# A change to a kernel

A Trainium2 kernel in Tile. Each change is traced through the code before it is run; then its result is given, and at the end why.

## The inputs

From the reference program:

~~~python
D_MODEL = 1024
BATCH = 1
SEQ = 512
DEPTH = 1
DEC_BATCH = 8
DEC_SEQ = 8
PAST_LEN = 256
PAGE_SIZE = 128
RWKV_HEADS = 8
RWKV_HEAD = 64
RWKV_W = RWKV_HEADS * RWKV_HEAD
DECAY_RANK = 64
AAA_RANK = 64
GATE_RANK = 160
RWKV_GN_EPS = 64e-5
NSA_HEADS = 8
NSA_KV = 2
HEAD_DIM = 64
HPG = NSA_HEADS // NSA_KV
NSA_W = NSA_HEADS * HEAD_DIM
KV_W = NSA_KV * HEAD_DIM
L_CMP = 32
D_CMP = 16
CMP_HID = 128
L_SEL = 64
N_SEL = 16
WINDOW = 512
Q_BLK = 128
ROT_DIM = HEAD_DIM // 4
ROPE_THETA = 500000.0
D_FF = -(-8 * D_MODEL // (3 * 256)) * 256
NORM_EPS = 1e-6
NEG = -1e30
FORCE = 1e6
RWKV_COLS = 3 * RWKV_W + DECAY_RANK + AAA_RANK + GATE_RANK
NSA_COLS = NSA_W + 6 * KV_W + 3 * NSA_HEADS
IN_COLS = RWKV_COLS + NSA_COLS + 2 * D_MODEL
RWKV_SPLITS = (RWKV_W, RWKV_W + DECAY_RANK, 2 * RWKV_W + DECAY_RANK, 3 * RWKV_W + DECAY_RANK, 3 * RWKV_W + DECAY_RANK + AAA_RANK)
NSA_SPLITS = tuple(NSA_W + i * KV_W for i in range(7))
kernel_name = 'rwkv7_nsa_gated_hybrid_step'
~~~

The reference program's inputs, by name, type and shape:

~~~text
x_prompt: float32 [1, 512, 1024]
x_sample: float32 [8, 8, 1024]
cache_cmp_kv: float32 [1, 20, 128, 2, 2, 64]
cache_slc_kv: float32 [1, 20, 128, 2, 2, 64]
cache_win_kv: float32 [1, 8, 256, 2, 2, 64]
state_rwkv: float32 [1, 8, 8, 64, 64]
state_rwkv_shift: float32 [1, 8, 1824]
page_table: int32 [8, 2]
g_mix: float32 [1, 1024]
w_in: float32 [1, 1024, 5176]
rwkv_mu: float32 [1, 1824]
rwkv_w0: float32 [1, 512]
rwkv_w_decay: float32 [1, 64, 512]
rwkv_a0: float32 [1, 512]
rwkv_w_aaa: float32 [1, 64, 512]
rwkv_w_gate: float32 [1, 160, 512]
rwkv_k_k: float32 [1, 512]
rwkv_k_a: float32 [1, 512]
rwkv_r_k: float32 [1, 8, 64]
rwkv_ln_w: float32 [1, 512]
rwkv_ln_b: float32 [1, 512]
nsa_pe_cmp: float32 [1, 2, 32, 64]
nsa_w_cmp1: float32 [1, 2, 32, 64, 128]
nsa_w_cmp2: float32 [1, 2, 128, 64]
w_br_rwkv: float32 [1, 512, 1024]
w_br_nsa: float32 [1, 512, 1024]
w_out: float32 [1, 1024, 1024]
g_ffn: float32 [1, 1024]
w_ffn_gate: float32 [1, 1024, 2816]
w_ffn_up: float32 [1, 1024, 2816]
w_ffn_down: float32 [1, 2816, 1024]
g_final: float32 [1024]
~~~

## The kernel

This version passes the check below. Parts that the changes do not touch are left out, as marked.

~~~python
import math
from contextlib import ExitStack
from itertools import cycle
from collections import deque
import numpy as np
import concourse.bass as bass
import concourse.tile as tile
from concourse import mybir
from concourse._compat import with_exitstack
F32 = mybir.dt.float32
F32R = mybir.dt.float32r
BF16 = mybir.dt.bfloat16
I32 = mybir.dt.int32
AF = mybir.ActivationFunctionType
ALU = mybir.AluOpType
AX = mybir.AxisListType
D = 1024
T = 512
DB = 8
DT = 8
TS = DB * DT
NTOK = T + TS
HALF = NTOK // 2
DFF = 2816
NFF = DFF // 128
NEGBIG = -1e30
KAPPA = 0.5 * math.exp(-0.5)
GN_EPS = 64e-5
EPS = 1e-6
C_R, C_WLO, C_K, C_V, C_ALO, C_GLO = 0, 512, 576, 1088, 1600, 1664
C_Q, C_KC, C_VC, C_KS, C_VS, C_KW, C_VW, C_GN = 1824, 2336, 2464, 2592, 2720, 2848, 2976, 3104
C_GR, C_GA = 3128, 4152
def shape_constants():
    p = np.arange(128)
    f = np.float32
    ident = np.eye(128, dtype=f)
# ... lines 37 to 41 left out
    gp = np.tile(np.concatenate([strict, incl], 1), (2, 1))
    gs = np.tile(np.concatenate([strict * same, incl * same], 1), (2, 1))
    causal = np.where(p[None, :] > p[:, None], f(NEGBIG), f(0.0)).astype(f)
    mat = np.concatenate([ident, bones, gp, gs, causal], 1).astype(f)
    half = 8
    inv = (f(500000.0) ** (-np.arange(half, dtype=f) / f(half))).astype(f)
    pos = np.concatenate([np.arange(T), np.tile(256 + np.arange(DT), DB)]).astype(f)
# ... lines 49 to 90 left out
FILL = (12, 0, 6, 2)
PULL = (3, 5, 3, 2)
TURNS = 'hhasAbsshsBShh3hssshshss'
@with_exitstack
def tile_hybrid_step(ctx: ExitStack, tc: tile.TileContext, I: dict, O: dict):
    nc = tc.nc
    MM = nc.tensor.matmul
    TR = nc.tensor.transpose
    V = nc.vector
    A = nc.scalar
    G = nc.gpsimd
    n_names = [0]
    scratch = ctx.enter_context(tc.tile_pool(name="scratch", bufs=1, space=bass.MemoryType.DRAM))
    def nm(s):
        n_names[0] += 1
        return f"{s}_{n_names[0]}"
    class Pool:
        def __init__(self, name, side="left", space=None):
            kw = {"space": space} if space else {"side": side}
            self.cm = tc.tile_pool(name=name, bufs=1, reuse_waits="tile", **kw)
            self.p = self.cm.__enter__()
        def close(self):
            self.cm.__exit__(None, None, None)
        def t(self, cols, name, tag=None, bufs=1, dt=F32):
            return self.p.tile([128, cols], dt, name=nm(name), tag=tag or name, bufs=bufs)
    psum = Pool("psum", space=bass.MemoryType.PSUM)
    banks = {t_: cycle(b) for t_, b in {
        "pd": (0, 1), "ps": (2, 3), "c0": (4, 5), "c1": (6, 7),
        "pS": (0, 1), "pT": (4, 5), "acc": (2,), "pc": (3,), "s0": (6,), "s1": (7,),
        "pdm": (3, 6, 7, 0, 1, 2), "pdf": (0, 1, 2, 3), "pss": (4, 5), "psf": (6, 7)}.items()}
    def PS(tag, name="ps"):
        return psum.p.tile([128, 512], F32, name=nm(name), tag=f"b{next(banks[tag])}", bufs=1)
    def f(ap):
        return ap.bitcast(F32)
    def dma(out, in_, eng=None):
        (eng or nc.sync).dma_start(out, in_)
    def tt(e, out, a, b, op):
        return e.tensor_tensor(out, a, b, op)
    def bc(ap, shape):
        return ap.to_broadcast(shape)
    def half(a):
        return slice(a * HALF, (a + 1) * HALF)
    def cut(a):
        return slice(a * 256, 256 + a * 320)
    base = Pool("base")
    ident, vec, dvec, cst = base.t(128, "ident"), base.t(64, "vec"), base.t(16, "dvec"), base.t(4, "cst")
    ones_r = base.t(128, "ones_r", dt=F32R)
    npow = base.t(32, "npow")
    c_eps, c_ln = (cst[:, i:i + 1] for i in range(2))
    def C(cols=NTOK, name="c", dt=F32):
        return base.t(592, name, "c", 3, dt)[:, 0:cols]
    def tiny(name="tiny"):
        return base.t(48, name, "tiny", 8)
    mat, bones = base.t(256, "mat"), base.t(128, "bones", dt=F32R)
    gmask = (mat[:, 0:128], mat[:, 128:256])
    kcmp, khb = base.t(132, "kcmp"), base.t(16, "khb")
    ident_b, causal_b = base.t(128, "ident_b", dt=BF16), base.t(128, "causal_b", dt=BF16)
    gt = base.t(120, "gt")
    held = Pool("held")
    yr = [held.t(NTOK, "yr", "yr", 4) for _ in range(4)]
    slots = Pool("slots")
    def narrow(tag, name, cols=NTOK, dt=F32):
        p = held if tag in ("o4", "o5", "o6", "o7") else slots
        return p.t(NTOK, name, tag, 1, dt)[:, 0:cols]
    def wide(tag, name, cols=2 * NTOK, dt=F32):
        return slots.t(2 * NTOK, name, tag, 1, dt)[:, 0:cols]
    def block(tag, name, dt=F32):
        return slots.t(10 * NTOK, name, tag, 1, dt)
    hx = [(narrow(f"h{2 * k}", "hh", dt=F32R), narrow(f"h{2 * k + 1}", "hl", dt=F32R)) for k in range(8)]
    scanm, g0 = (narrow(n_, n_) for n_ in ("scanm", "g0"))
    lw, la, g1 = (narrow(n_, n_, dt=F32R) for n_ in ("tw", "la", "g1"))
    shT, so = base.t(15 * 8, "shT"), base.t(15 * 9, "so")
    xp, xsm = I["x_prompt"][0], I["x_sample"].rearrange("b t d -> (b t) d")
    def load_x(t_, j):
        if j < 4:
            dma(t_, xp[j * 128:(j + 1) * 128])
        else:
            dma(t_[0:64], xsm)
        return t_
    x_all, x_two = block("X", "xt"), block("Y", "xt")
    vrow = base.t(128, "vrow", "vrow")
# ... lines 172 to 180 left out
    RP = [[(C_WLO, 0, 64), (C_ALO, 64, 64)], [(C_GLO, 0, 128)], [(C_GLO + 128, 0, 32)]]
# ... lines 182 to 187 left out
        for (c0, off, n) in RP[0]:
# ... lines 189 to 192 left out
        for ti, c0, n in ((3, C_R, 4), (7, C_K, 8)):
# ... lines 194 to 199 left out
    def constants():
        q = nc.sync
        dma(scanm, I["k_tab"][2], q)
        dma(mat, I["k_mat"][:, 256:512], q)
        for x, c0 in enumerate((128, 512)):
            dma(two[:, x * 128:x * 128 + 128], I["k_mat"][:, c0:c0 + 128], q)
        dma(kcmp, I["k_cmp"], q)
        dma(khb, I["k_hb"], q)
    def vc(i):
        return vec[:, i:i + 1]
    def rms_scale(st, n, width):
        V.tensor_scalar(st[0:n, 8:8 + width], st[0:n, 0:width], 1.0 / D, EPS, ALU.mult, ALU.add)
        tt(G, st[0:n, 16:16 + width], st[0:n, 8:8 + width], npow[0:n, 0:width], ALU.pow)
    ORDER = mybir.DependencyInfo(mybir.DependencyClass.NoSync, mybir.DependencyReason.DATA)
    def behind(i_, after):
        tc.add_manual_dep(i_.ins, after.ins.name, ORDER, reason="order of the engine's work")
    def start():
# ... lines 217 to 237 left out
        for c, (j0, j1) in ((0, (0, 2)), (1, (2, 5))):
            for k in range(8):
                hh, hl = hx[k]
                pt = PS(next(trb))
                for j in range(j0, j1):
                    n = 128 if j < 4 else 64
                    last = TR(pt[:, (j - j0) * 128:(j - j0) * 128 + n], xts[j][0:n, k * 128:(k + 1) * 128], ident[0:n, 0:n])
                pt = pt[:, 0:cut(c).stop - cut(c).start]
                A.mul(hh[:, cut(c)], pt, vc(k))
                if (c, k) in ((0, 0), (1, 0)):
                    p_ = RP[c]
                    ahead[p_[0][0]] = wcols(w_in, p_, raw=raws[c], e=(V.tensor_copy, (G, V)[c]))
                split = V.scalar_tensor_tensor(hl[:, cut(c)], pt, vc(k), f(hh[:, cut(c)]), ALU.mult, ALU.subtract)
        return last, split
    def start_mixers(after, split):
        pv = PS("c0")
        behind(TR(pv[:, 0:64], vrow2[0:64], ident[0:64, 0:64]), after)
        A.copy(vec[:, 16:64], pv[:, 16:64])
        V.tensor_scalar(dvec[:, 0:4], vec[:, V_W0:V_W0 + 4], 0.5, None, ALU.mult)
# ... lines 257 to 259 left out
        for ti in range(15):
            c0 = RP[ti][0][0] if ti else 1824
            behind(TR(pv[:, ti * 8:ti * 8 + 8], shrow[:, c0:c0 + 128], ident[0:8, 0:8]), after)
        A.copy(shT, pv[:, 0:120])
        V.tensor_copy(ident_b, ident)
        behind(V.tensor_copy(bones, two[:, 0:128]), split)
        behind(V.tensor_copy(causal_b, two[:, 128:256]), split)
    def wload(fill):
        raw = base.t(1024, "wraw", "wraw", 2)
        fill(raw)
        return raw
    def wsplit(fill, n, hi_lo=None, raw=None, e=(A.copy, V)):
        raw = raw or wload(fill)
        hi, lo = hi_lo or (base.t(1024, "whi", "whi", 2, F32R), base.t(1024, "wlo", "wlo", 2, F32R))
        e[0](hi[:, 0:n], raw[:, 0:n])
        tt(e[1], lo[:, 0:n], raw[:, 0:n], f(hi[:, 0:n]), ALU.subtract)
        return hi, lo
    def wfill(src, pieces, kt=8):
        def fill(raw):
            r = raw[:, 0:kt * 128].rearrange("p (k c) -> p k c", c=128)
            for (c0, off, n) in pieces:
                dma(r[:, :, off:off + n], src[:, c0:c0 + n].rearrange("(k p) c -> p k c", p=128))
        return fill
    def wcols(src, pieces, kt=8, **kw):
        hi, lo = wsplit(wfill(src, pieces, kt), kt * 128, **kw)
        return [(hi[:, k * 128:k * 128 + 128], lo[:, k * 128:k * 128 + 128]) for k in range(kt)]
    anchor = [None]
    def mm3(pt, ws, xs, c, first=True, last=True):
        n, w_ = len(ws), c.stop - c.start
        for k in range(n):
            (wh, wl), (xh, xl) = ws[k], xs[k]
            for j, (w, x) in enumerate(((wh, xh), (wh, xl), (wl, xh))):
                i_ = MM(pt[:, 0:w_], lhsT=w, rhs=x[:, c], start=first and k == 0 and j == 0,
                        stop=last and k == n - 1 and j == 2)
                if j == 0 and anchor[0] is not None:
                    behind(i_, anchor[0])
    def dense(ws, xs, evac, tag="pd"):
        for a in range(2):
            pt = PS(tag, "pd")
            mm3(pt, ws, xs, half(a))
            evac(half(a), pt[:, 0:HALF])
    def split_act(src, hi, lo, scale=None, e=None):
        if scale is None:
            A.copy(hi, src)
            tt(e or V, lo, src, f(hi), ALU.subtract)
        else:
            A.mul(hi, src, scale)
            V.scalar_tensor_tensor(lo, src, scale, f(hi), ALU.mult, ALU.subtract)
    w_in, ahead, early = I["w_in"][0], {}, {}
    def proj(pieces, evac):
        ws = ahead.pop(pieces[0][0], None) or wcols(w_in, pieces, raw=early.pop(pieces[0][0], None))
        for a in range(2):
            pt = PS("pd", "pd")
            for k in range(8):
                mm3(pt, ws[k:k + 1], hx[k:k + 1], cut(a), k == 0, k == 7)
                yield
            evac(cut(a), pt[:, 0:cut(a).stop - cut(a).start])
    def small_mm(terms, evac, tag="ps"):
        for a in range(2):
            pt = PS(tag, "sm")
            for i, (l, r) in enumerate(terms):
                MM(pt[:, 0:HALF], lhsT=l, rhs=r[:, half(a)], start=i == 0, stop=i == len(terms) - 1)
            evac(half(a), pt[:, 0:HALF])
    def shifted(pieces, ti, new, then):
        pe = []
        def evac(c, pt):
            if not pe:
                pe.append(C(577, name="pe"))
                G.memset(pe[0][:, 0:1], 0.0)
            A.copy(pe[0][:, 1 + c.start:1 + c.stop], pt)
        yield from proj(pieces, evac)
        pe, x = pe[0], new()
        cur = pe[:, 1:577]
        tt(G, x, pe[:, 0:576], cur, ALU.subtract)
        tt(V, x[:, T:NTOK:8], shT[:, ti * 8:ti * 8 + 8], cur[:, T:NTOK:8], ALU.subtract)
        V.scalar_tensor_tensor(x, x, vc(16 + ti), cur, ALU.mult, ALU.add)
        V.tensor_copy(so[:, ti * 9:ti * 9 + 9], pe[:, 512:577:8])
        then(x, pe)
    def lora_decay(x, pe):
        A.activation(x[0:64], x[0:64], AF.Tanh)
        A.copy(lw[0:64], x[0:64])
        tt(V, lw[64:128], x[0:64], f(lw[0:64]), ALU.subtract)
        have["lora"] = A.copy(la[64:128], x[64:128])
        tt(V, la[0:64], x[64:128], f(la[64:128]), ALU.subtract)
    def lora_gate(x, pe):
        A.activation(g0, x, AF.Tanh, scale=0.5)
        G.tensor_scalar(g0, g0, 0.5, 0.5, ALU.mult, ALU.add)
    def lora_rest(x, pe):
        A.activation(x[0:32], x[0:32], AF.Tanh, scale=0.5)
        G.tensor_scalar(x[0:32], x[0:32], 0.5, 0.5, ALU.mult, ALU.add)
# ... lines 350 to 353 left out
        pt, p2 = PS("ps"), PS("ps")
# ... lines 355 to 364 left out
    def pull(n):
        while n and tiles:
            if next(tiles[0], 1) is None:
                n -= 1
            else:
                tiles.popleft()
    def need(*key):
        while key not in have:
            pull(1)
        return have[key]
    LORA_REST = [(C_GLO + 128, 0, 32), (C_GN, 32, 96)]
    def lora_tiles():
        xs = lambda: C(name="xs")
        for ti, (pieces, then) in enumerate(((RP[0], lora_decay), (RP[1], lora_gate),
                                             (LORA_REST, lora_rest))):
            tiles.append(shifted(pieces, ti, xs, then))
    def pair_tiles(i):
        for n_, b0, new in (("k", 7, lambda: narrow("o0", f"k{i}")), ("r", 3, lambda: narrow("o7", f"r{i}")),
                            ("v", 11, lambda: C(name="v"))):
            def then(x, pe, n_=n_):
                have[n_, i] = x
            tiles.append(shifted(RP[b0 + i], b0 + i, new, then))
    def chunks(ap):
        return ap.rearrange("p (c s) -> p c s", s=64)
    state, inv, bks = [], [], []
    def rw_tiles():
        state.extend(block(x, "state") for x in "XY")
        inv.extend(wide(x, x) for x in ("im", "iw"))
        bks.extend(wide(x, x) for x in ("bk0", "bk1"))
    def rw_state_tiles(i):
        t_ = state[i % 2]
        S = {"i": i, "par": i % 2, "ct": f"c{i % 2}"}
        w = 2 * NTOK
        S["ag"] = [t_[:, h * w:h * w + w].rearrange("p (c x) -> p c x", c=9) for h in range(2)]
        S["sv"] = t_[:, 4 * w:5 * w].rearrange("p (c h x) -> p c h x", c=9, h=2)
        S["btgb"] = t_[:, 2 * w:4 * w].rearrange("p (c h x) -> p c h x", c=9, h=2)
        S["bt"], S["gb"] = (S["btgb"][:, :, :, k * 64:k * 64 + 64] for k in range(2))
        S["agh"] = t_[:, 0:2 * w].rearrange("p (h c x) -> p c h x", h=2, c=9)
        S["lam"] = slots.t(32, "lam", "lam", 2).rearrange("p (h c) -> p h c", h=2)
        return S
    def pairs_out(pv_, mk, gb, ag):
        n = pv_.shape[1]
        for (rows, x) in ((slice(64, 128), 0), (slice(0, 64), 64)):
            tt(V, gb[rows], pv_[0:64, :, x:x + 64], bc(mk[0:64, None, x:x + 64], [64, n, 64]), ALU.mult)
        tt(V, ag[64:128], pv_[64:128], bc(mk[64:128, None, :], [64, n, 128]), ALU.mult)
# ... lines 410 to 412 left out
        kk, k2 = narrow("o1", "kk"), narrow("o2", "k2")
        A.activation(k2, k, AF.Square, scale=vc(V_KK + i))
# ... lines 415 to 417 left out
        th, a = narrow("o3", "th"), narrow("o4", "a")
        raw, w = slots.t(128, "wr"), slots.t(512, "wl", "wg0", 1, F32R)
# ... lines 420 to 437 left out
        A.activation(en, cum, AF.Exp, scale=KAPPA)
        ec, em = cum, th
        A.activation(ec, cum, AF.Exp, scale=-KAPPA)
        A.activation(em, th, AF.Exp, scale=-KAPPA)
        G.tensor_scalar(kk, k, vc(V_KK + i), None, ALU.mult)
        A.activation(k2, k2, AF.Ln, scale=2.0 ** 20)
        A.activation(k2, k2, AF.Exp, bias=c_ln, scale=-0.5)
# ... lines 445 to 453 left out
        for c0 in (0, 4, 8):
# ... lines 455 to 482 left out
        pt = PS("ps")
# ... lines 484 to 490 left out
        pt = PS("ps")
# ... lines 492 to 494 left out
    NU = 18
    def rw_inverse(S):
        d1 = scratch.tile([2, NU, 2, 16, 16], F32, name=nm(f"d1p{S['i']}"), tag="d1", bufs=2)
        d2 = scratch.tile([2, 2, NU, 2, 16, 16], F32, name=nm(f"d2p{S['i']}"), tag="d2", bufs=2)
# ... lines 499 to 524 left out
        for t_ in (S["b1"][64:128], S["wt"][64:96]):
            tc.add_manual_dep(G.memset(t_, 0.0).ins, S["scaled"].ins.name, ORDER, reason="behind the scalings")
        for k in range(2):
            o = 64 + k * 32
            G.tensor_copy(S["b1"][o:o + 16, :, 0:16], bc(ident[o:o + 16, None, o:o + 16], [16, NU, 16]))
# ... lines 530 to 538 left out
        gu, dt, b1, wt = S["gb"].rearrange("p c h x -> p (c h) x"), S["dt"], S["b1"], S["wt"]
# ... lines 540 to 575 left out
    def rw_transposed_reads(S):
        for h in range(2):
            for c0 in (0, 4, 8):
                m = min(4, 9 - c0)
                pt = PS(S["ct"])
                for c in range(m):
                    TR(pt[0:64, c * 128:c * 128 + 128], S["ag"][h][:, c0 + c, 0:64], ident)
                A.copy(S["at"][h][:, c0:c0 + m], pt[0:64, 0:m * 128].rearrange("p (c x) -> p c x", x=128))
    def rw_fold_inverse(S):
        for cs in ([(c, 0) for c in range(8)], [(c, 1) for c in range(8)], [(8, h) for h in range(2)]):
            pw = PS(S["ct"])
            for x, (c, h) in enumerate(cs):
                MM(pw[:, x * 64:x * 64 + 64], lhsT=S["at"][h][:, c], rhs=S["gb"][64:128, c, h], start=True, stop=True)
            n, (c, h) = len(cs), cs[0]
            A.copy(S["ag"][h][:, 0:8, 0:64] if n == 8 else S["agh"][:, 8, :, 0:64],
                   pw[:, 0:n * 64].rearrange("p (c s) -> p c s", s=64))
        G.memset(S["gb"][64:128], 0.0)
    def rw_state(S, i, h):
        s0 = slots.t(512, "s0n", f"zt{S['par']}")
        dma(s0[0:64].rearrange("p (b j) -> p b j", b=8), I["state_rwkv"][0][:, 2 * i + h].rearrange("b i j -> i b j"))
        pt = PS(S["ct"])
        for b in range(8):
            TR(pt[0:64, b * 64:b * 64 + 64], s0[0:64, b * 64:b * 64 + 64], ident[0:64, 0:64])
        s0t = slots.t(512, "s0t", f"s0{h}")
        A.copy(s0t[0:64], pt[0:64])
        return s0t
# ... lines 602 to 647 left out
    def gate_weights(i, after):
        cols = slice(i * 128, i * 128 + 128)
        wg, w1 = slots.t(256, "wgate", "wg1"), slots.t(128, "w1", dt=F32R)
        dma(wg[:, 0:128], I["rwkv_w_gate"][0][0:128, cols])
        dma(wg[0:32, 128:256], I["rwkv_w_gate"][0][128:160, cols])
        for q in (slice(0, 32), slice(32, 64)):
            behind(A.copy(w1[q], wg[0:32, 128:256]), after)
        tt(V, w1[64:96], wg[0:32, 128:256], f(w1[0:32]), ALU.subtract)
        G.memset(f(w1[96:128]), 0.0)
        return wg, w1
# ... lines 658 to 664 left out
        def cc(name):
            return next(ccs)
        def two(ap):
            return ap.rearrange("p (h i) -> p h i", i=64)
# ... lines 669 to 702 left out
        st = slots.t(32, "gnst", "gnst", 2)
# ... lines 704 to 713 left out
        p2, pt = PS(ct), PS(ct)
# ... lines 715 to 723 left out
    def shift_out():
        for (t0, n) in ((0, 8), (8, 7)):
            pt = PS("pc")
            m = n * 9
            TR(pt[0:m, 0:128], so[:, t0 * 9:t0 * 9 + m], ident)
            st = C(128, name="sho")
            A.copy(st[0:m], pt[0:m, 0:128])
            for ti in range(t0, t0 + n):
                for (c0, off, w) in RP[ti]:
                    r0 = (ti - t0) * 9
                    dma(O["p_shift"][0, :, c0:c0 + w], st[r0:r0 + 1, off:off + w])
                    dma(O["s_shift"][0, :, c0:c0 + w], st[r0 + 1:r0 + 9, off:off + w])
    N = {}
    SHUF = list(range(8, 16)) + list(range(8)) + list(range(16, 32))
    def rope(raw, out, tmp):
        V.stream_shuffle(tmp, raw, SHUF)
        tt(V, tmp, tmp, N["sin"], ALU.mult)
        tt(G, out, raw, N["cos"], ALU.mult)
        tt(V, out, out, tmp, ALU.add)
    nsp = scratch.tile([10, 128, NTOK], F32, name="nsp", tag="nsp", bufs=1)
    NS = [[(C_KS, 0, 128)], [(C_VS, 0, 128)], [(C_KW, 0, 128)], [(C_VW, 0, 128)], [(C_KC, 0, 128)], [(C_VC, 0, 128)]]
    NS += [[(C_Q + i * 64, 0, 64), (C_Q + (i + 4) * 64, 64, 64)] for i in range(4)]
    def project(j):
        def evac(cs, pt):
            t_ = half_tile("nsp", cs)
            A.mul(t_, pt, 0.125) if j > 5 else A.copy(t_, pt)
            dma(nsp[j][:, cs], t_)
        return proj(NS[j], evac)
    def projected(j, t_):
        dma(t_, nsp[j])
        return t_
    def to_tokens(x, main, last, name, j):
        pt, p2 = PS("ps"), PS("ps")
        for b in range(4):
# ... lines 758 to 769 left out
    def half_tile(name, cols):
        return base.t(320, name, "ge", 2)[:, 0:cols.stop - cols.start]
    def key_stack(kr, g, kh, kl):
        own, other = slice(g * 64, g * 64 + 64), slice(64 - g * 64, 128 - g * 64)
        src = kr[own, 0:T]
        A.copy(kh[own], src)
        A.copy(kh[other], src)
        tt(V, kl[own], src, f(kh[own]), ALU.subtract)
        tt(V, kl[other], src, f(kh[own]), ALU.subtract)
        return kh, kl
    def ns_project():
        for n_, i, tag in (("cos", 0, "scanm"), ("sin", 1, "tw")):
# ... lines 782 to 799 left out
    ZW = 164
    def page_ids():
        pt_i = base.p.tile([1, 16], I32, name="ptab", tag="ptab", bufs=1)
        dma(pt_i, I["page_table"].rearrange("(o b) p -> o (b p)", o=1))
        N["ptab"] = pt_i
    def page_index(i):
        return nc.sync.value_load(N["ptab"][0:1, i:i + 1], min_val=0, max_val=I["cache_cmp_kv"].shape[1] - 1)
    def load_page(dst, cache, i):
        v = page_index(i)
        dma(dst, cache[bass.ds(v, 1)].rearrange("o t k g d -> (o t) (k g d)"))
# ... lines 810 to 826 left out
    def cmp_pages(k):
        for i in (2 * k, 2 * k + 1):
            dst = N["cp"][k][i % 2 * 64:i % 2 * 64 + 64, 0:512].rearrange("p (kg two d) -> two p kg d", two=2, d=64)
            v = page_index(i)
            src = I["cache_cmp_kv"][0][bass.ds(v, 1)].rearrange("o (p two) k g d -> two (o p) (k g) d", two=2)
            for x in range(2):
                dma(dst[x], src[x])
# ... lines 834 to 838 left out
        def put(pt, n0):
            src = pt.rearrange("p (g n l) -> p g n l", g=2, l=8)
            oh, ol = (z[:, :, :, n0:n0 + 32].rearrange("p l g n -> p g n l") for z in (zh, zl))
            A.copy(oh, src)
            tt(V, ol, src, f(oh), ALU.subtract)
        pt = PS("pc")
# ... lines 845 to 861 left out
    def cmp_hidden(c):
# ... lines 863 to 866 left out
        for hf in range(2):
            def fill(raw, hf=hf):
                dma(raw.rearrange("p (k c) -> p k c", c=128), w1[:, hf * 8:hf * 8 + 8])
            wh, wl = wsplit(fill, 1024)
# ... lines 871 to 875 left out
        bias = tiny("cb")
        V.tensor_copy(bias[:, 0:1], po[:, 0, 160:161])
        V.tensor_scalar(bias[:, 1:2], bias[:, 0:1], 0.5, None, ALU.mult)
        th = slots.t(640, "cth", "ye")
        th, hb = (th[:, x * 320:x * 320 + 320].rearrange("p (g n) -> p g n", g=2) for x in range(2))
# ... lines 881 to 913 left out
    def value_cat(bi, vtok):
        v5 = N["V"][:, bi * 1024:bi * 1024 + 1024].rearrange("p (b g x d) -> p b g x d", b=4, g=2, x=2)
        for b in range(4):
            src = vtok[:, b].rearrange("p (g d) -> p g d", g=2)
            A.copy(v5[:, b, :, 0], src)
            tt(V, v5[:, b, :, 1], src, f(v5[:, b, :, 0]), ALU.subtract)
        return v5
    def ns_operands():
        st = slots.t(288, "ast", "invt")
        N["ast"] = cycle([st[:, x * 4:x * 4 + 4] for x in range(64)])
        N["V"] = block("X", "vcat", F32R)
        N["pt"] = [(t_[:, 0:512], t_[:, 512:1024]) for t_ in [N["V"][:, x * 1024:x * 1024 + 1024] for x in (2, 3, 4)]]
        for bi, name in enumerate(("slc", "win")):
            vr = projected(2 * bi + 1, C(name="vraw"))
            vt = wide(f"bk{bi}", "vtok")
            N.setdefault("vt", []).append(vt)
            to_tokens(vr, vt[:, 0:T], vt[:, T:640], name, 1)
            N[name]["vtok"] = vt[:, 0:640].rearrange("p (b c) -> p b c", c=128)
            N[name]["vcat"] = value_cat(bi, N[name]["vtok"])
# ... lines 933 to 941 left out
        for (src, dst) in ((N["qr"], qbr), (N["qraw"], qbu)):
# ... lines 943 to 986 left out
    def next_pt():
        n_pt[0] += 1
        return N["pt"][n_pt[0] % len(N["pt"])]
    def ns_head(h):
# ... lines 991 to 997 left out
        for bi, name in ((1, "slc"), (2, "win")):
            br = N[name]
            kh, kl = br["kst"][g]
            for hf in range(2):
                ptx = [next_pt() for _ in range(hf + 1)]
                pth, ptl = ([t_[x] for t_ in ptx] for x in range(2))
                for q in range(2):
# ... lines 1005 to 1015 left out
                    P = slots.t(w, "P", tag)
# ... lines 1017 to 1042 left out
    def ns_compressed(i):
        po = PS("pS", "acc")
        q, p_ = slice(64 * (i % 2), 64 * (i % 2) + 64), N["pct"][i // 2]
        for j, (x, y) in enumerate(((0, 0), (0, 1), (1, 0))):
            MM(po, lhsT=N["vcc"][q, x * 128:x * 128 + 128], rhs=p_[y][q], start=j == 0, stop=j == 2)
        tt(V, N["qr"][i][:, 0:T], N["qr"][i][:, 0:T], po, ALU.add)
# ... lines 1049 to 1051 left out
    def ns_sample():
# ... lines 1053 to 1064 left out
        def softmax(pS, n, q, b):
            st = slots.t(8, "sst", "sst", 4)
            V.tensor_reduce(st[:, 0:1], pS, AX.X, ALU.max, negate=True)
            tag, w = next(sP_tags)
            P = slots.t(w, "sP", tag)[:, 0:n]
            A.activation(P, pS, AF.Exp, bias=st[:, 0:1], accum_out=st[:, 1:2])
            V.reciprocal(st[:, 2:3], st[:, 1:2])
            G.tensor_scalar(P, P, st[:, 2:3], gs[:, q * 3 + b:q * 3 + b + 1], ALU.mult, ALU.mult)
            return P
        smb = {}
        for n_, w in (("k_smc", 512), ("k_smn", 256)):
# ... lines 1076 to 1079 left out
        for bi, name in ((1, "slc"), (2, "win")):
            br = N[name]
            for q in range(4):
# ... lines 1083 to 1110 left out
                P = softmax(pS[:, 0:320], 320, q, bi)
# ... lines 1112 to 1116 left out
                PT = slots.t(384, "sPT", next(sPT_tags))[:, 0:384]
# ... lines 1118 to 1132 left out
        for q in range(4):
# ... lines 1134 to 1137 left out
            P = softmax(pS, 128, q, 0)
            TR(pT, P, ident)
            PT = slots.t(384, "sPT", next(sPT_tags))[:, 0:128]
# ... lines 1141 to 1149 left out
    gsp = scratch.tile([16, 128, NTOK], F32, name="gsp", tag="gsp", bufs=1)
    def gate(c):
        def evac(cs, pt):
            t_ = half_tile("gate", cs)
            A.activation(t_, pt, AF.Tanh, scale=0.5)
            dma(gsp[c][:, cs], t_)
        return proj([((C_GR if c < 8 else C_GA) + (c % 8) * 128, 0, 128)], evac)
    def br_weights(src, c2, permuted):
        def fill(raw):
            r = raw.rearrange("p (k c) -> p k c", c=256)
            cols = slice(c2 * 256, c2 * 256 + 256)
            if permuted:
                v = src.rearrange("(g i d) c -> g d i c", g=2, i=4)
                for g in range(2):
                    dma(r[g * 64:g * 64 + 64], v[g][:, :, cols])
            else:
                dma(r, src[:, cols].rearrange("(k p) c -> p k c", p=128))
        hi, lo = wsplit(fill, 1024)
        return [[(hi[:, k * 256 + x * 128:k * 256 + x * 128 + 128], lo[:, k * 256 + x * 128:k * 256 + x * 128 + 128])
                 for k in range(4)] for x in range(2)]
    def merge_all(mp):
# ... lines 1171 to 1180 left out
        for c2 in range(4):
            ts_ = {}
            for k, (src, permuted) in enumerate(((I["w_br_rwkv"][0], False), (I["w_br_nsa"][0], True))):
                ws = br_weights(src, c2, permuted)
                for x in range(2):
                    t_ = mp.t(NTOK, "gt", "gtile", 4)
                    dma(t_, gsp[k * 8 + c2 * 2 + x])
                    dense(ws[x], sp[k], lambda cs, pt, t_=t_: V.scalar_tensor_tensor(t_[:, cs], t_[:, cs], 1.0, pt, ALU.add, ALU.mult), "pdm")
                    ts_[k, x] = t_
            for x in range(2):
                tt(G, ts_[0, x], ts_[0, x], ts_[1, x], ALU.add)
                mh, ml = mp.t(NTOK, "mh", "m", 16, F32R), mp.t(NTOK, "ml", "m", 16, F32R)
                split_act(ts_[0, x], mh, ml, 0.5)
                out.append((mh, ml))
        return out
    def residual(xpool, x2p):
        xt2 = [load_x(xpool.t(1024, "xt", "xt", 5), j) for j in range(5)]
        x2 = []
        for k in range(8):
            pt, p2 = PS("pss"), PS("pss")
            for j in range(4):
                TR(pt[:, j * 128:(j + 1) * 128], xt2[j][:, k * 128:(k + 1) * 128], ident)
            TR(p2[:, 0:64], xt2[4][0:64, k * 128:(k + 1) * 128], ident[0:64, 0:64])
            t_ = x2p.t(NTOK, "x2", "x2", 8)
            A.copy(t_[:, 0:T], pt)
            A.copy(t_[:, T:NTOK], p2[:, 0:64])
            x2.append(t_)
        return x2
    def out_proj(mrg, x2, x2p):
        h2, rs = [], x2p.t(NTOK, "rs2")
        for c in range(8):
            def evac(cs, pt, c=c):
                tt(V, x2[c][:, cs], x2[c][:, cs], pt, ALU.add)
            dense(wcols(I["w_out"][0], [(c * 128, 0, 128)]), mrg, evac, "pdf")
            sq = C(name="xsq") if c else rs
            A.activation(sq, x2[c], AF.Square)
            if c:
                tt(G if c < 7 else V, rs, rs, sq, ALU.add)
            hh, hl = x2p.t(NTOK, "h2h", "h2", 16, F32R), x2p.t(NTOK, "h2l", "h2", 16, F32R)
            split_act(x2[c], hh, hl, vc(8 + c))
            h2.append((hh, hl))
        sh, sl = C(NTOK, "sqh", F32R), C(NTOK, "sql", F32R)
        split_act(rs, sh, sl)
        pss = [PS("pss", "pss") for _ in range(2)]
        for a in range(2):
            for j, s_ in enumerate((sh, sl)):
                MM(pss[a][:, 0:HALF], lhsT=ones_r, rhs=s_[:, half(a)], start=j == 0, stop=j == 1)
        for a in range(2):
            A.activation(rs[:, half(a)], pss[a][:, 0:HALF], AF.Ln, bias=c_eps, scale=1.0 / D)
        A.activation(rs, rs, AF.Exp, scale=-0.5)
        return h2, rs
    def ffn(fp, h2, rs, x2):
        act = []
        for j in range(NFF):
            sg = C(name="sg")
            def ev_gate(cs, pt, sg=sg):
                tt(V, sg[:, cs], pt, rs[:, cs], ALU.mult)
                A.activation(sg[:, cs], sg[:, cs], AF.Silu)
            dense(wcols(I["w_ffn_gate"][0], [(j * 128, 0, 128)]), h2, ev_gate, "pdf")
            up = C(name="up")
            def ev_up(cs, pt, sg=sg, up=up):
                tt(V, up[:, cs], pt, rs[:, cs], ALU.mult)
            dense(wcols(I["w_ffn_up"][0], [(j * 128, 0, 128)]), h2, ev_up, "pdf")
            tt(G, sg, sg, up, ALU.mult)
            ah, al = fp.t(NTOK, f"ah{j}", dt=F32R), fp.t(NTOK, f"al{j}", dt=F32R)
            split_act(sg, ah, al)
            act.append((ah, al))
        return act
    def down_finish(fp, act, x2):
        gf, o = fp.t(1024, "gf"), fp.t(5 * 1024, "o").rearrange("p (j c) -> p j c", j=5)
        part = fp.t(40, "part").rearrange("p (j c) -> p j c", j=5)
        dma(gf, I["g_final"].rearrange("(o n) -> o n", o=1).to_broadcast([128, D]))
        cuts = ((0, 8), (8, 8), (16, NFF - 16))
        def weights(c, k0, n, hi_lo=None):
            return wcols(I["w_ffn_down"][0][k0 * 128:(k0 + n) * 128], [(c * 128, 0, 128)], n, hi_lo=hi_lo)
        def tokens(c, groups):
            cs = slice(c * 128, c * 128 + 128)
            for (j0, j1) in groups:
                n = 128 if j0 < 4 else 64
                pt = PS("psf")
                for j in range(j0, j1):
                    TR(pt[0:n, (j - j0) * 128:(j - j0) * 128 + 128], x2[c][:, j * 128:j * 128 + n], ident)
                w = j1 - j0
                src = pt[0:n, 0:w * 128].rearrange("p (j c) -> p j c", j=w)
                sq = C(256, name="fsq")[0:n, 0:w * 128].rearrange("p (j c) -> p j c", j=w)
                A.activation(sq, src, AF.Square)
                V.tensor_reduce(part[0:n, j0:j1, c], sq, AX.X, ALU.add)
                tt(V, o[0:n, j0:j1, cs], src, bc(gf[0:n, None, cs], [n, w, 128]), ALU.mult)
        def finish(j0, j1):
            st, n = tiny("fst"), 128 if j0 < 4 else 64
            V.tensor_reduce(st[0:n, 0:j1 - j0], part[0:n, j0:j1], AX.X, ALU.add)
            rms_scale(st, n, j1 - j0)
            for j in range(j0, j1):
                sc = st[0:n, 16 + j - j0:17 + j - j0]
                if j % 2 == 0:
                    V.tensor_scalar(o[0:n, j], o[0:n, j], sc, None, ALU.mult)
                else:
                    A.mul(o[0:n, j], o[0:n, j], sc)
                if j < 4:
                    dma(O["y_prompt"][0, j * 128:(j + 1) * 128], o[:, j])
                else:
                    dma(O["y_sample"].rearrange("b t d -> (b t) d"), o[0:64, j])
        for c in range(7):
            pts = [PS("pdf", "pd") for _ in range(2)]
            for (k0, n) in cuts:
                w = weights(c, k0, n)
                for a in range(2):
                    mm3(pts[a], w, act[k0:k0 + n], half(a), k0 == 0, k0 + n == NFF)
            for a in range(2):
                tt(V, x2[c][:, half(a)], x2[c][:, half(a)], pts[a][:, 0:HALF], ALU.add)
            tokens(c, ((0, 2), (2, 4), (4, 5)))
        last = (fp.t(1024, "whi7", dt=F32R), fp.t(1024, "wlo7", dt=F32R))
        ws = [weights(7, k0, n, last if k0 == 0 else None) for (k0, n) in cuts]
        for a, groups in ((1, ((2, 4), (4, 5))), (0, ((0, 2),))):
            pt = PS("pdf", "pd")
            for (k0, n), w in zip(cuts, ws):
                mm3(pt, w, act[k0:k0 + n], cut(a), k0 == 0, k0 + n == NFF)
            tt(V, x2[7][:, cut(a)], x2[7][:, cut(a)], pt[:, 0:cut(a).stop - cut(a).start], ALU.add)
            for g_ in groups:
                tokens(7, (g_,))
                finish(*g_)
    last = start()
    lora_tiles()
    pull(1)
    early[RP[2][0][0]] = wload(wfill(w_in, LORA_REST))
    vectors()
    constants()
    start_mixers(*last)
    rw_tiles()
    spare = iter([project(j) for j in range(10)] + [gate(c) for c in range(16)])
    def spares(n):
        tiles.extend(g_ for _, g_ in zip(range(n), spare))
    def ops(i):
        S = rw_state_tiles(i)
        rw_operands(S, i)
        rw_inverse(S)
        rw_transposed_reads(S)
        return S
# ... lines 1319 to 1326 left out
    def fold(i):
        with tc.high_priority():
            rw_merge_inverse(S_of[i])
            rw_fold_inverse(S_of[i])
    fold(0)
    for i in range(4):
# ... lines 1333 to 1341 left out
        if i < 2:
            S_of.append(ops(i + 2))
    pull(1000)
    ns_cmp_start()
# ... lines 1346 to 1349 left out
    def samples(n):
        for _ in range(n):
            next(smp, None)
    def ring_one():
        N["pt"].append(tuple(slots.t(640, "pt", f"{x}1", 1, F32R)[:, 0:512] for x in ("cc", "yb")))
    def ring_more():
        t_ = N["pct_"]
        N["pt"] += [(t_[:, x * 1024:x * 1024 + 512], t_[:, x * 1024 + 512:x * 1024 + 1024]) for x in (2, 3, 4)]
# ... lines 1358 to 1363 left out
    samples(100)
    for i in range(4):
        ns_compressed(i)
    slots.close()
    x2p = Pool("x2", "right")
    mp = Pool("m", "right")
    xpool = Pool("xt")
    x2 = residual(xpool, x2p)
    mrg = merge_all(mp)
    xpool.close()
    held.close()
    h2p = Pool("h2")
    h2, rs = out_proj(mrg, x2, h2p)
    mp.close()
    fp = Pool("ffn", "right")
    act = ffn(fp, h2, rs, x2)
    h2p.close()
    fin = Pool("fin")
    down_finish(fin, act, x2)
    fin.close()
    fp.close()
    x2p.close()
    psum.close()
    base.close()
_OUT = [
    ("y_prompt", (1, 512, 1024)), ("y_sample", (8, 8, 1024)),
    ("p_cmp", (1, 1, 512, 2, 2, 64)), ("p_slc", (1, 1, 512, 2, 2, 64)), ("p_win", (1, 1, 512, 2, 2, 64)),
    ("p_rwkv", (1, 1, 8, 64, 64)), ("p_shift", (1, 1, 1824)),
    ("s_cmp", (1, 8, 8, 2, 2, 64)), ("s_slc", (1, 8, 8, 2, 2, 64)), ("s_win", (1, 8, 264, 2, 2, 64)),
    ("s_rwkv", (1, 8, 8, 64, 64)), ("s_shift", (1, 8, 1824)),
]
def kernel(**inputs):
    import concourse.bacc as bacc
    from concourse.bass_utils import run_bass_kernel_spmd
    nc = bacc.Bacc("TRN2", target_bir_lowering=False, num_devices=1)
    arrays, ins, outs = {}, {}, {}
    named = {k: np.ascontiguousarray(v) for k, v in inputs.items()}
    named.update(shape_constants())
    for name, a in named.items():
        key = f"in_{name}"
        arrays[key] = a
        ins[name] = nc.dram_tensor(key, a.shape, mybir.dt.from_np(a.dtype), kind="ExternalInput").ap()
    for name, shape in _OUT:
        outs[name] = nc.dram_tensor(f"out_{name}", shape, F32, kind="ExternalOutput").ap()
    with tile.TileContext(nc, schedule_with_timeline_sim=True) as tc:
        tile_hybrid_step(tc, ins, outs)
    r = run_bass_kernel_spmd(nc, [arrays], core_ids=[0])
    return tuple(r.results[0][f"out_{name}"] for name, _ in _OUT)
TCK = dict(schedule_with_timeline_sim=True)
~~~

## The check

Each version is built for the chip and then run in the instruction-level simulator with its race detector on. The run must end, and the outputs must be finite and agree with the reference within bounds. A version can fail by a data race, a semaphore race, a deadlock, NaN or inf, wrong values, a read of memory that it has not written, or a refusal by the build. The simulator fills memory that was never written with NaN and refuses most reads of bytes that still belong to an earlier tile. Tile gives a tile its slot at its first write; tiles of one tag take their slots in the order in which the code first writes them, while other ready work may be reordered; a deadlock over slots is found when the kernel is built.

## Change 1, to the kernel above

~~~diff
--- before.py
+++ after.py
@@ -117,7 +117,8 @@
     banks = {t_: cycle(b) for t_, b in {
         "pd": (0, 1), "ps": (2, 3), "c0": (4, 5), "c1": (6, 7),
         "pS": (0, 1), "pT": (4, 5), "acc": (2,), "pc": (3,), "s0": (6,), "s1": (7,),
-        "pdm": (3, 6, 7, 0, 1, 2), "pdf": (0, 1, 2, 3), "pss": (4, 5), "psf": (6, 7)}.items()}
+        "pdm": (3, 6, 7, 0, 1, 2), "pdf": (0, 1, 2, 3), "pss": (4, 5), "psf": (6, 7),
+        "pdg": (0, 1, 2), "pdu": (3, 4, 5, 6, 7)}.items()}
     def PS(tag, name="ps"):
         return psum.p.tile([128, 512], F32, name=nm(name), tag=f"b{next(banks[tag])}", bufs=1)
     def f(ap):
@@ -1225,34 +1226,124 @@
         for a in range(2):
             for j, s_ in enumerate((sh, sl)):
                 MM(pss[a][:, 0:HALF], lhsT=ones_r, rhs=s_[:, half(a)], start=j == 0, stop=j == 1)
+        ln, root = x2p.t(NTOK, "ln"), x2p.t(NTOK, "root")
         for a in range(2):
-            A.activation(rs[:, half(a)], pss[a][:, 0:HALF], AF.Ln, bias=c_eps, scale=1.0 / D)
-        A.activation(rs, rs, AF.Exp, scale=-0.5)
-        return h2, rs
-    def ffn(fp, h2, rs, x2):
-        act = []
-        for j in range(NFF):
-            sg = C(name="sg")
-            def ev_gate(cs, pt, sg=sg):
-                tt(V, sg[:, cs], pt, rs[:, cs], ALU.mult)
+            A.activation(ln[:, half(a)], pss[a][:, 0:HALF], AF.Ln, bias=c_eps, scale=1.0 / D)
+        A.activation(rs, ln, AF.Exp, scale=-0.5)
+        A.activation(root, ln, AF.Exp, scale=0.5)
+        A.activation(ln, ln, AF.Exp)
+        epsv = x2p.t(8, "epsv")
+        pts = [PS("pss", "pss") for _ in range(2)]
+        for j in range(5):
+            n = 128 if j < 4 else 64
+            pt = pts[j // 4][0:n, j % 4 * 128:j % 4 * 128 + 128]
+            TR(pt, ln[:, j * 128:j * 128 + n], ident)
+            A.mul(epsv[0:n, j:j + 1], pt[:, 0:1], EPS)
+        return h2, rs, root, epsv
+    class Ffn:
+        def __init__(self, h2, rs, root, x2):
+            self.h2, self.rs, self.root, self.x2 = h2, rs, root, x2
+            self.tp, self.fp = Pool("tokens"), Pool("ffn", "right")
+            self.act, self.sg = {}, {}
+        def close(self):
+            self.tp.close()
+        def slot(self, j, part, name, dt=F32R):
+            return self.fp.t(NTOK, name, f"a{part}{j % 8}", dt=dt)
+        def combine(self):
+            x0, x1 = half(0), half(1)
+            self.T = []
+            for k in range(4):
+                a, b = (self.slot(k + 4 * q, "h", "hs", F32) for q in range(2))
+                for t_, kk in ((a, k), (b, k + 4)):
+                    A.mul(t_, self.x2[kk], vc(8 + kk))
+                u, w = (self.slot(k + 4 * q, "l", "tsum", F32) for q in range(2))
+                t1, t2, t3, t4 = u[:, x0], w[:, x0], w[:, x1], u[:, x1]
+                tt(V, t3, a[:, x1], b[:, x1], ALU.subtract)
+                tt(V, t2, t3, a[:, x0], ALU.subtract)
+                tt(V, t1, a[:, x0], a[:, x1], ALU.subtract)
+                tt(V, t4, t2, b[:, x0], ALU.add)
+                parts = []
+                for src in (w, u):
+                    hi, lo = (self.tp.t(NTOK, n_, "T", 16, F32R) for n_ in ("th", "tl"))
+                    split_act(src, hi, lo)
+                    parts.append((hi, lo))
+                self.T.append(parts)
+        def scale_rows(self):
+            for t_ in self.x2:
+                tt(V, t_, t_, self.root, ALU.mult)
+        def gate(self, j):
+            sg = self.sg[j] = self.tp.t(NTOK, "sg", "sg", 4)
+            def evac(cs, pt):
+                tt(V, sg[:, cs], pt, self.rs[:, cs], ALU.mult)
                 A.activation(sg[:, cs], sg[:, cs], AF.Silu)
-            dense(wcols(I["w_ffn_gate"][0], [(j * 128, 0, 128)]), h2, ev_gate, "pdf")
-            up = C(name="up")
-            def ev_up(cs, pt, sg=sg, up=up):
-                tt(V, up[:, cs], pt, rs[:, cs], ALU.mult)
-            dense(wcols(I["w_ffn_up"][0], [(j * 128, 0, 128)]), h2, ev_up, "pdf")
-            tt(G, sg, sg, up, ALU.mult)
-            ah, al = fp.t(NTOK, f"ah{j}", dt=F32R), fp.t(NTOK, f"al{j}", dt=F32R)
-            split_act(sg, ah, al)
-            act.append((ah, al))
-        return act
-    def down_finish(fp, act, x2):
+            dense(wcols(I["w_ffn_gate"][0], [(j * 128, 0, 128)]), self.h2, evac, "pdg")
+        def up_weights(self, j):
+            src = I["w_ffn_up"][0]
+            r0, r1, s0 = (self.tp.t(1024, n_, n_) for n_ in ("ur0", "ur1", "us0"))
+            s1 = self.tp.t(512, "us1", "us1")
+            lo_, hi_ = slice(0, 512), slice(512, 1024)
+            for x in range(2):
+                c0 = (j + x) * 128
+                v = src[:, c0:c0 + 128].rearrange("(k p) c -> p k c", p=128)
+                for t_, q in ((r0, 0), (r1, 1)):
+                    dma(t_[:, x * 512:x * 512 + 512].rearrange("p (k c) -> p k c", c=128), v[:, q * 4:q * 4 + 4])
+            tt(V, s0[:, hi_], r0[:, hi_], r1[:, hi_], ALU.add)
+            tt(V, s0[:, lo_], r0[:, lo_], r0[:, hi_], ALU.add)
+            tt(V, r0[:, hi_], r0[:, lo_], s0[:, hi_], ALU.add)
+            tt(V, s1, r1[:, lo_], r0[:, hi_], ALU.add)
+            out = []
+            for raw, n in ((r0, 1024), (s0, 1024), (r1, 1024), (s1, 512)):
+                hi, lo = (self.tp.t(1024, n_, n_, 3, F32R) for n_ in ("uhi", "ulo"))
+                A.copy(hi[:, 0:n], raw[:, 0:n])
+                tt(V, lo[:, 0:n], raw[:, 0:n], f(hi[:, 0:n]), ALU.subtract)
+                for q in range(0, n, 512):
+                    out.append([(hi[:, q + k * 128:q + k * 128 + 128], lo[:, q + k * 128:q + k * 128 + 128])
+                                for k in range(4)])
+            return out
+        def up(self, j):
+            wa11, wf2, wf3, wf1, wa12, wa22, wf4 = self.up_weights(j)
+            x0, x1 = half(0), half(1)
+            b1, b2 = self.h2[0:4], self.h2[4:8]
+            tw, tu = ([t_[q] for t_ in self.T] for q in range(2))
+            ta, tb, tc_ = (self.tp.t(NTOK, "ut", n_) for n_ in ("uta", "utb", "utc"))
+            g0_, g1_ = self.sg.pop(j), self.sg.pop(j + 1)
+            pa, pb, pc, pd, pe = (PS("pdu", "pu") for _ in range(5))
+            def P(pt, ws, xs, c, first=True):
+                mm3(pt, ws, xs, c, first)
+                return pt[:, 0:HALF]
+            p1 = P(pa, wa11, b1, x0)
+            A.copy(ta[:, x0], p1)
+            p6 = P(pb, wf2, tw, x0)
+            u2 = ta[:, x1]
+            tt(V, u2, p6, ta[:, x0], ALU.add)
+            p7 = P(pc, wf3, tw, x1)
+            u3 = tb[:, x0]
+            tt(V, u3, p7, u2, ALU.subtract)
+            p5 = P(pd, wf1, tu, x0)
+            tt(V, tc_[:, x1], u3, p5, ALU.subtract)
+            c11 = P(pa, wa12, b2, x0, False)
+            tt(V, g0_[:, x0], c11, g0_[:, x0], ALU.mult)
+            p4 = P(pe, wa22, tu, x1)
+            tt(V, tc_[:, x0], u3, p4, ALU.add)
+            tt(G, g1_, g1_, tc_, ALU.mult)
+            p3 = P(pd, wf4, b2, x1, False)
+            tt(V, tb[:, x1], p3, u2, ALU.add)
+            tt(V, g0_[:, x1], tb[:, x1], g0_[:, x1], ALU.mult)
+            for x, g_ in ((0, g0_), (1, g1_)):
+                hi_lo = tuple(self.slot(j + x, part, "act") for part in "hl")
+                split_act(g_, *hi_lo)
+                self.act[j + x] = hi_lo
+        def weights(self, c, k0, n, hi_lo=None):
+            return wcols(I["w_ffn_down"][0][k0 * 128:(k0 + n) * 128], [(c * 128, 0, 128)], n, hi_lo=hi_lo)
+        def add_down(self, c, k0, n):
+            def evac(cs, pt):
+                tt(V, self.x2[c][:, cs], self.x2[c][:, cs], pt, ALU.add)
+            dense(self.weights(c, k0, n), [self.act[k] for k in range(k0, k0 + n)], evac, "pdg")
+    def down_finish(fp, ff, epsv):
         gf, o = fp.t(1024, "gf"), fp.t(5 * 1024, "o").rearrange("p (j c) -> p j c", j=5)
         part = fp.t(40, "part").rearrange("p (j c) -> p j c", j=5)
         dma(gf, I["g_final"].rearrange("(o n) -> o n", o=1).to_broadcast([128, D]))
-        cuts = ((0, 8), (8, 8), (16, NFF - 16))
-        def weights(c, k0, n, hi_lo=None):
-            return wcols(I["w_ffn_down"][0][k0 * 128:(k0 + n) * 128], [(c * 128, 0, 128)], n, hi_lo=hi_lo)
+        x2, k0, n_last = ff.x2, 16, NFF - 16
         def tokens(c, groups):
             cs = slice(c * 128, c * 128 + 128)
             for (j0, j1) in groups:
@@ -1269,7 +1360,8 @@
         def finish(j0, j1):
             st, n = tiny("fst"), 128 if j0 < 4 else 64
             V.tensor_reduce(st[0:n, 0:j1 - j0], part[0:n, j0:j1], AX.X, ALU.add)
-            rms_scale(st, n, j1 - j0)
+            V.scalar_tensor_tensor(st[0:n, 8:8 + j1 - j0], st[0:n, 0:j1 - j0], 1.0 / D, epsv[0:n, j0:j1], ALU.mult, ALU.add)
+            tt(G, st[0:n, 16:16 + j1 - j0], st[0:n, 8:8 + j1 - j0], npow[0:n, 0:j1 - j0], ALU.pow)
             for j in range(j0, j1):
                 sc = st[0:n, 16 + j - j0:17 + j - j0]
                 if j % 2 == 0:
@@ -1281,20 +1373,12 @@
                 else:
                     dma(O["y_sample"].rearrange("b t d -> (b t) d"), o[0:64, j])
         for c in range(7):
-            pts = [PS("pdf", "pd") for _ in range(2)]
-            for (k0, n) in cuts:
-                w = weights(c, k0, n)
-                for a in range(2):
-                    mm3(pts[a], w, act[k0:k0 + n], half(a), k0 == 0, k0 + n == NFF)
-            for a in range(2):
-                tt(V, x2[c][:, half(a)], x2[c][:, half(a)], pts[a][:, 0:HALF], ALU.add)
+            ff.add_down(c, k0, n_last)
             tokens(c, ((0, 2), (2, 4), (4, 5)))
-        last = (fp.t(1024, "whi7", dt=F32R), fp.t(1024, "wlo7", dt=F32R))
-        ws = [weights(7, k0, n, last if k0 == 0 else None) for (k0, n) in cuts]
+        w = ff.weights(7, k0, n_last)
         for a, groups in ((1, ((2, 4), (4, 5))), (0, ((0, 2),))):
-            pt = PS("pdf", "pd")
-            for (k0, n), w in zip(cuts, ws):
-                mm3(pt, w, act[k0:k0 + n], cut(a), k0 == 0, k0 + n == NFF)
+            pt = PS("pdg", "pd")
+            mm3(pt, w, [ff.act[k] for k in range(k0, NFF)], cut(a))
             tt(V, x2[7][:, cut(a)], x2[7][:, cut(a)], pt[:, 0:cut(a).stop - cut(a).start], ALU.add)
             for g_ in groups:
                 tokens(7, (g_,))
@@ -1373,15 +1457,30 @@
     xpool.close()
     held.close()
     h2p = Pool("h2")
-    h2, rs = out_proj(mrg, x2, h2p)
+    h2, rs, root, epsv = out_proj(mrg, x2, h2p)
     mp.close()
-    fp = Pool("ffn", "right")
-    act = ffn(fp, h2, rs, x2)
+    ff = Ffn(h2, rs, root, x2)
+    for j in range(0, NFF, 2):
+        for x in range(2):
+            if j + x > 3:
+                ff.gate(j + x)
+        if j == 0:
+            ff.gate(0)
+            ff.gate(1)
+            ff.combine()
+            ff.gate(2)
+            ff.gate(3)
+            ff.scale_rows()
+        ff.up(j)
+        if j in (6, 14):
+            for c in range(8):
+                ff.add_down(c, j - 6, 8)
+    ff.close()
     h2p.close()
     fin = Pool("fin")
-    down_finish(fin, act, x2)
+    down_finish(fin, ff, epsv)
     fin.close()
-    fp.close()
+    ff.fp.close()
     x2p.close()
     psum.close()
     base.close()
~~~

### Trace

1. Hunks in order.
- `banks`: adds `"pdg": (0, 1, 2)` and `"pdu": (3, 4, 5, 6, 7)`. Tags b0 to b7 still cover eight banks.
- `out_proj`: adds tiles `ln`, `root` (576 columns) and `epsv` (8 columns) through its argument `x2p`. It computes Ln, three Exps and five transposes into the "pss" banks.
- `ffn` becomes class `Ffn`. Pool "tokens" is on the left and "ffn" on the right. `combine`, `scale_rows`, `gate`, `up_weights`, `up` and `add_down` are new. New tags are T, sg, ur0, ur1, us0, us1, uhi, ulo, uta, utb and utc; of the old ah and al tags, ah0..al7 stay.
- `down_finish`: only k 16..21 remain, `epsv` enters `finish`, and `whi7`/`wlo7` go.
- Driver: gates, ups and partial downs are interleaved. `ff.close()` and `h2p.close()` precede `down_finish`.

2. Weight algebra. Is `up` a correct seven-product scheme? `r0` holds A11 | A21 and `r1` holds A12 | A22. Then f1 = A21+A22, f3 = A11+A21, f2 = A11+f1 (written over A21 after its last read), and f4 = A12+f2. Token sums are t3 = B12-B22, t2 = t3-B11, t1 = B11-B12, t4 = t2+B21.
- `u2 = p6 + p1` = f2·t2 + A11·B11, and `u3 = p7 - u2`.
- `u3 - p5`: the B11 coefficient is f2-A11-f1 = 0, B12 gives f3-f2+f1 = A21, and B22 gives f2-f3 = A22. Right.
- `u3 + p4`: B11 gives f2-A11-A22 = A21, B21 gives A22, and B12 gives f3-f2+A22 = 0. Right.
- `p3 + u2`: B11 gives f1-f2+A11 = 0, B12 gives f2-f1 = A11, and B22 gives f4-f2 = A12. Right.

The unpacking `wa11, wf2, wf3, wf1, wa12, wa22, wf4` matches r0, s0, r1, s1 in halves.

3. Accumulation after a read. `p1` is copied from `pa`, then `P(pa, wa12, b2, x0, False)` adds to it. Do the written-bits survive? The Trainium skill's PSUM page says that, transposes of 1- or 2-byte elements aside, only a TensorE write with the first flag clears bits, and that a synchronised read of a partial sum is permitted. `pa` and `pd` each stay one tile in their own bank ("pdu" gives five different banks for five tiles), so no other group clears them. The Tile dependency orders the copy before the later matmul. This suspicion closes.

4. Scaling. `up` omits `rs`, so the activation is larger by `root` = exp(0.5·ln). `scale_rows` multiplies x2 by `root`, so every later down product adds at the same scale. The final mean square carries root², and `epsv` = EPS·exp(ln) = EPS·root². At j = 0, `combine` reads x2 before `scale_rows` writes it, in code order. The first `add_down` comes after j = 6. The values agree.

5. Transposes of `ln`. Does each column of `pt` hold the wanted value? `ln` is computed from the output of an all-ones matmul, so all partitions hold the token's value, and `pt[:, 0:1]` is the per-token scalar. The last piece is `ln[:, 512:576]` with n = 64, output `[64, 128]`, in `pts[1]`. Legal.

6. Slot reuse of act tags. `slot(j, part)` uses j % 8. At j = 8 the tile act[0] must be released, and its last readers are the `add_down` calls after j = 6, for k 0..7, issued earlier. At j = 16 the calls after j = 14 read k 8..15. The last block, 16..21, uses residues 0..5, read in `down_finish`. `combine` puts its temporaries in residues 0..7 before `up(0)`, and their readers (`split_act`) precede. No slot cycle appears here.

7. "tokens" rotation. sg has 4 buffers. Gates 0..3 fill them and `up(0)` pops 0 and 1; at j = 2 both x are 2 and 3, so no gate runs. At j = 4, gates 4 and 5 take the slots of 0 and 1, whose last reads are in `up(0)`. uhi has 3 buffers and four allocations per `up`. The fourth waits for the first (A11, S2), which is read by p1 and p6, and those precede all uses of the fourth. That closes.

8. Space. Does the new live set fit? Per partition, in bytes.
- "h2": rs2 2304, h2 16 × 2304 = 36864, ln and root 4608, epsv at least 32. The sum is 43808.
- "tokens": T is 4 k × 2 sources × 2 parts = 16 tiles, 36864; sg 4 × 2304 = 9216; ur0, ur1, us0 12288; us1 2048; uhi and ulo 2 × 3 × 4096 = 24576; uta, utb, utc 6912. The sum is 91904.
- "ffn" right: 16 tags × 2304 = 36864.
- "x2" right: 8 × 2304 = 18432.
- "base", printed tiles only: ident 512, vec 256, dvec 64, cst 16, ones_r 512, npow 128, c 3 × 2368 = 7104, tiny 8 × 192 = 1536, mat 1024, bones 512, kcmp 528, khb 64, ident_b and causal_b 512, gt 480, shT 480, so 540, vrow 512, wraw, whi and wlo 3 × 8192 = 24576, ge 2560, ptab 64. The sum is 41980.

The total is 43808 + 91904 + 36864 + 18432 + 41980 = 232988.

9. Against the limit. The Trainium skill's SBUF page gives 224 KiB active = 229376, of which about 208 KiB = 212992 is usable after the descriptor scratch. 232988 exceeds the usable size by 19996 and even the full active size by 3612. Could the pools not coexist? "tokens" and "ffn" open in `Ffn.__init__` while `h2p` is open, `x2p` and `base` close only at the end, and `mp`, `xpool`, `held` and `slots` are already gone and not counted. Each tag reserves its own buffers, so nothing shares.

10. Cross-check with the passing code. base 41980 + x2 18432 + h2 39168 + ffn 44 × 2304 = 101376 gives 200956, under 212992. The count method agrees with a version that builds. Left-out lines can only add base tiles, so the overflow cannot shrink.

11. Remaining place: who holds `epsv`? The call is `out_proj(mrg, x2, h2p)`, so the argument named `x2p` is really `h2p` and `epsv` lives in pool "h2". `h2p.close()` runs before `down_finish(fin, ff, epsv)`, where `finish` reads `epsv[0:n, j0:j1]`. That is a use after its pool is closed. Whether that is refused, races or happens to survive is not settled by the printed lines, and it would come after the space question.

12. Weighing. The product scheme, scaling, banks and rotations hold. The space overflow is certain on every schedule and is met while the pools are placed, before any simulation. The late `epsv` read ranks second. The forecast is a build refusal for lack of SBUF space.

Verdict before the run: the build refuses it (chance of passing: 5 in 100).

### Result

The version was refused by the build.

~~~text
ValueError: Not enough space for pool "ffn" with 36 kb per partition, max_allocated=0 in MemoryType.SB. There was 13.46875 kb per partition left
  Pool allocated at kernel.py:111
  line 1508, in kernel: tile_hybrid_step(tc, ins, outs)
  line 1486, in tile_hybrid_step: base.close()
  line 113, in close: self.cm.__exit__(None, None, None)
~~~

## Trying a fix

Steps 8 and 9 found it: pool "ffn" asks for 36 kb (16 × 2304 bytes) and 13.46875 kb, or 13792 bytes, were left, so 23072 bytes are missing. Dropping `uhi` and `ulo` for base's `whi` and `wlo` frees 24576. Step 11's closed-pool `epsv` moves to `tiny`.

~~~diff
--- before.py
+++ after.py
@@ -1233,5 +1233,5 @@
         A.activation(root, ln, AF.Exp, scale=0.5)
         A.activation(ln, ln, AF.Exp)
-        epsv = x2p.t(8, "epsv")
+        epsv = tiny("epsv")
         pts = [PS("pss", "pss") for _ in range(2)]
         for j in range(5):
@@ -1294,5 +1294,5 @@
             out = []
             for raw, n in ((r0, 1024), (s0, 1024), (r1, 1024), (s1, 512)):
-                hi, lo = (self.tp.t(1024, n_, n_, 3, F32R) for n_ in ("uhi", "ulo"))
+                hi, lo = (base.t(1024, n_, n_, 2, F32R) for n_ in ("whi", "wlo"))
                 A.copy(hi[:, 0:n], raw[:, 0:n])
                 tt(V, lo[:, 0:n], raw[:, 0:n], f(hi[:, 0:n]), ALU.subtract)
~~~

The pool then sees 13792 + 24576 + 32 = 38400 bytes for 36864, leaving 1536. With two buffers the third split waits for p1 and p6, the fourth for p7 and p5; none of these needs a later split, so no slot cycle arises. `epsv` and three `fst` tiles fit the eight `tiny` buffers. The risk left is a hidden fault in numbers, or accumulation resumed in `pa` and `pd` after a stop. Chance of passing: 77 in 100.

The patched version stopped with an error in the simulator.

~~~text
RuntimeError: I-9730: start=False matmul into pu_1437_9673 outside an open accumulation group in that PSUM bank (none started, already stopped, or the data belongs to another group): missing start=True?
~~~

### A second try, on top of the first

The run shows that the first try's faults are gone: the build passed, and a fault that they hid now shows. Tile `pu_1437_9673` is written by a matmul with start=False outside an open group. In `up`, `P(pa, wf1...)` is not the pattern, but `P(pa, wa11, b1, x0)` and `P(pd, wf1, tu, x0)` are: each runs `mm3` with `last` left True, so both groups stop. `P(pa, wa12, b2, x0, False)` and `P(pd, wf4, b2, x1, False)` then resume them. This repair leaves no group of `up` resumed after its stop. Holding both open would rest on reads of open groups. Instead the two products get tiles of their own, and the vector engine adds p1 and p5 in fp32. The other printed start=False matmuls stay inside their groups.

~~~diff
--- before.py
+++ after.py
@@ -1308,5 +1308,5 @@
             ta, tb, tc_ = (self.tp.t(NTOK, "ut", n_) for n_ in ("uta", "utb", "utc"))
             g0_, g1_ = self.sg.pop(j), self.sg.pop(j + 1)
-            pa, pb, pc, pd, pe = (PS("pdu", "pu") for _ in range(5))
+            pa, pb, pc, pd, pe, pf, pg = (PS("pdu", "pu") for _ in range(7))
             def P(pt, ws, xs, c, first=True):
                 mm3(pt, ws, xs, c, first)
@@ -1322,11 +1322,13 @@
             p5 = P(pd, wf1, tu, x0)
             tt(V, tc_[:, x1], u3, p5, ALU.subtract)
-            c11 = P(pa, wa12, b2, x0, False)
-            tt(V, g0_[:, x0], c11, g0_[:, x0], ALU.mult)
+            tt(V, tb[:, x1], u2, p5, ALU.add)
+            c11 = P(pf, wa12, b2, x0)
+            tt(V, ta[:, x0], c11, ta[:, x0], ALU.add)
+            tt(V, g0_[:, x0], ta[:, x0], g0_[:, x0], ALU.mult)
             p4 = P(pe, wa22, tu, x1)
             tt(V, tc_[:, x0], u3, p4, ALU.add)
             tt(G, g1_, g1_, tc_, ALU.mult)
-            p3 = P(pd, wf4, b2, x1, False)
-            tt(V, tb[:, x1], p3, u2, ALU.add)
+            p3 = P(pg, wf4, b2, x1)
+            tt(V, tb[:, x1], p3, tb[:, x1], ALU.add)
             tt(V, g0_[:, x1], tb[:, x1], g0_[:, x1], ALU.mult)
             for x, g_ in ((0, g0_), (1, g1_)):
~~~

Every product now starts and stops its own group, so the message cannot recur in `up`. The sums stay the same: p1 + A12·B21, and p5 + u2 + f4·B22. Seven tiles rotate over five banks; `pf` waits for the copy of p1 and `pg` for the read of p6, both free of later work. SBUF use is unchanged. The remaining risk is the tolerance of the seven-product scheme or another fault not yet reached. Chance of passing: 85 in 100.

The patched version passed the check.

The run confirms that the patched version builds and agrees with the reference; it was not run on a chip. The patch cures the space fault, giving up the separate three-buffer split storage and the resumed sums in `pa` and `pd`. No run tested the `epsv` move alone. The message does not say which of the two resumed groups it met.

## Why change 1 failed

Pools open at the same time must fit one partition together; the first message enforces this, and step 9 has the usable size. Before the change, no "tokens" pool stood beside "ffn", and step 10's total fitted.

The second fault has its own rule: the simulator takes a matmul without the start flag, issued as `mm3` issues it, only inside an open group. `mm3` stops its group by default. Before the change, `proj` and `down_finish` passed `last` as false until the final piece. The Trainium skill's PSUM page gives the stop flag no observable effect on the chip, so only the simulator's group check objected to the resumed sums. The second try therefore satisfies that check by moving two additions to the vector engine; it mends no arithmetic fault.

On a chip. The build refuses this version, so no program exists and nothing reaches a chip.

The trace in hindsight. The forecast was right. Steps 8 and 9 decided it; step 8's printed sum recounts to 232988 and step 9's excess over 212992 to 19996. The message's shortfall is 3076 more, likely from unprinted base tiles, as step 10 allowed, and from padding. Step 11's late read of `epsv` stands as a reading of the code: it lived in "h2", closed before `down_finish`. The patched version takes it from `tiny`; the effect of the late read alone was not run. Step 6 names `split_act` as the reader of all of `combine`'s temporaries, but those in the "h" slots are read by the `tt` lines that form the sums; they too precede `up(0)`, so its conclusion stands. Step 3 argued from the written-bits and did not ask whether the simulator lets a stopped group be resumed. The second run showed that it does not for the matmuls of `up`. The patched version resumes no group in `up` and passes.

To carry over. When a change adds a pool beside ones that stay open, sum every tag's columns times buffers over all pools open together and compare with the usable SBUF size. Check too which pool a helper's argument really names before its tiles are read after a close, and whether a matmul that adds to an earlier sum finds its group still open.
